# Modulated hybrid block: depthwise convolution, pooling, bidirectional SSD, gated FFN

A Trainium2 kernel in Tile, and a series of changes to it. Each change is traced through the code, then its result is given.

The kernel keeps 512 tokens of 1024 channels as eight [128, 512] tiles; four `ada_block` calls turn `cct` into shift and scale columns, and `make_h` writes the modulated input as high and low float32r halves in `hh`. The weights of `load_unit` come through `load_raw` on `nc.sync` into three `wr` slots, are split by ScalarE and VectorE into `whi` and `wlo`, and `mm3` adds three TensorE products per 128-row block in PSUM. Generators for the 31-tap convolution, the layer norm, the context branch and the SSD scan are advanced by `pump` between `win_tile` calls, so their instructions are interleaved in the code order. The pooling and convolution results meet in `mrg` in DRAM, `g0d` keeps the gate of the SSD result there, and the output projection, the FFN and the final norm follow. Recorded read and write dependencies order the engines, and each tag hands out its slots in the order in which the code first writes its tiles.

## The inputs

The reference program's inputs, by name, type and shape:

~~~text
x: float32 [1, 512, 1024]
c: float32 [1, 1024]
ctx: float32 [1, 256, 1024]
c_ctx: float32 [1024]
w_ada: float32 [1, 1024, 6144]
b_ada: float32 [1, 6144]
norm1_g: float32 [1, 1024]
norm2_g: float32 [1, 1024]
w_in: float32 [1, 1024, 7968]
ssd_conv_w: float32 [1, 5, 1536]
ssd_conv_b: float32 [1, 1536]
ssd_a_log: float32 [1, 2, 16]
ssd_dt_bias: float32 [1, 2, 16]
ssd_d: float32 [1, 16]
ssd_norm_g: float32 [1, 1024]
ssd_w_out: float32 [1, 1024, 1024]
cv_dw_w: float32 [1, 31, 768]
cv_dw_b: float32 [1, 768]
cv_ln_g: float32 [1, 768]
cv_ln_b: float32 [1, 768]
cv_w_out: float32 [1, 768, 1024]
pool_w: float32 [1, 4, 192, 256]
pool_scale: float32 [1, 1024]
w_out: float32 [1, 1024, 1024]
ffn_w_gate: float32 [1, 1024, 2816]
ffn_w_up: float32 [1, 1024, 2816]
ffn_w_down: float32 [1, 2816, 1024]
final_g: float32 [1024]
~~~

## The kernel

This version passes the check below.

~~~python
from collections import deque
from contextlib import ExitStack
import concourse.bass as bass
import concourse.tile as tile
from concourse import mybir
from concourse._compat import with_exitstack
F32 = mybir.dt.float32
F32R = mybir.dt.float32r
AF = mybir.ActivationFunctionType
ALU = mybir.AluOpType
P = 128
T = 512
TC = 256
KT = 8
EPS = 1e-6
NFF = 22
VEC_FIELDS = [
    ("b_ada", 48),
    ("norm1_g", 8),
    ("norm2_g", 8),
    ("final_g", 8),
    ("conv_b", 12),
    ("conv_w", 60),
    ("dw_b", 6),
    ("dw_w", 186),
    ("ln_g", 6),
    ("ln_b", 6),
    ("pool_s", 8),
    ("ssd_g", 8),
    ("rowmask", 4),
]
VEC_OFF = {}
_o = 0
for _n, _w in VEC_FIELDS:
    VEC_OFF[_n] = _o
    _o += _w
NVEC = _o
@with_exitstack
def hybrid_block(ctx, tc, x, cx, cck, cc, wad0, wada, vec, prm, cst, inv, onehot, win, wdt, wcv, wpl, wso, wout, wgu, wdn, out):
    nc = tc.nc
    V = nc.vector
    S = nc.scalar
    PE = nc.tensor
    per = ctx.enter_context(tc.tile_pool(name="per", bufs=1))
    psum = ctx.enter_context(tc.tile_pool(name="psum", bufs=1, space=bass.MemoryType.PSUM))
    dram = ctx.enter_context(tc.tile_pool(name="dram", bufs=1, space=bass.MemoryType.DRAM))
    uid = [0]
    def nm(s):
        uid[0] += 1
        return f"{s}_{uid[0]}"
    def pt(pool, shape, tag, bufs, dt=F32):
        return pool.tile(shape, dt, tag=tag, name=nm(tag), bufs=bufs)
    def mmp():
        return pt(psum, [P, T], "mm", 3)
    def psp():
        return pt(psum, [P, T], "ps", 4)
    def tmp():
        return pt(per, [P, T], "tmp", 4)
    def ldt():
        return pt(per, [P, T], "ld", 3)
    vec_t = per.tile([P, NVEC], F32, tag="vec", name="vec_t")
    nc.sync.dma_start(vec_t, vec)
    def vc(field, i, n=1):
        o = VEC_OFF[field] + i
        return vec_t[:, o : o + n]
    cst_t = per.tile([P, 5, P], F32, tag="cst", name="cst_t")
    ident, u_inc, l_inc, s_gt, s_lt = (cst_t[:, i, :] for i in range(5))
    inv_t = per.tile([P, 6, 8], F32, tag="inv", name="inv_t")
    prm_t = per.tile([P, 80], F32, tag="prm", name="prm_t")
    ones_t = {}
    for key, val in (("1024", 1.0 / 1024), ("768", 1.0 / 768), ("512", 1.0 / 512), ("1", 1.0)):
        ones_t[key] = per.tile([P, P], F32, tag="ones" + key, name="ones" + key)
        V.memset(ones_t[key], val)
    eps_t = per.tile([P, 1], F32, tag="eps", name="eps_t")
    V.memset(eps_t, EPS)
    mod_l = per.tile([P, 48], F32, tag="modl", name="mod_l")
    mod_c = per.tile([P, 16], F32, tag="modc", name="mod_c")
    m1_l = per.tile([P, 8], F32, tag="m1l", name="m1_l")
    m1_c = per.tile([P, 8], F32, tag="m1c", name="m1_c")
    m2_l = per.tile([P, 8], F32, tag="m2l", name="m2_l")
    neg = per.tile([P, 22], F32, tag="neg", name="neg")
    lng_n, ssg_n, fin_n = neg[:, 0:6], neg[:, 6:14], neg[:, 14:22]
    def load_raw(src, n):
        raw = pt(per, [P, 1024], "wr", 3)
        nc.sync.dma_start(raw[:, :n], src)
        return raw
    def load_unit(src, n=1024):
        raw = load_raw(src, n)
        with tc.high_priority():
            hi = pt(per, [P, 1024], "whi", 3, F32R)
            lo = pt(per, [P, 1024], "wlo", 3, F32R)
            S.copy(hi[:, :n], raw[:, :n])
            V.tensor_tensor(lo[:, :n], raw[:, :n], hi[:, :n], ALU.subtract)
        return hi, lo
    def split(dst_hi, dst_lo, src):
        S.copy(dst_hi, src)
        V.tensor_tensor(dst_lo, src, dst_hi, ALU.subtract)
    def mm3(o, w, col, rhs, first, last):
        hi, lo = w
        rh, rl = rhs
        PE.matmul(o, hi[:, col : col + P], rh, start=first, stop=False)
        PE.matmul(o, hi[:, col : col + P], rl, start=False, stop=False)
        PE.matmul(o, lo[:, col : col + P], rh, start=False, stop=last)
    def rnorm(ms, n, r):
        y0 = tmp()[:, :n]
        S.activation(y0, ms, AF.Abs_reciprocal_sqrt, bias=eps_t)
        a = tmp()[:, :n]
        V.tensor_tensor(a, y0, y0, ALU.mult)
        V.scalar_tensor_tensor(a, ms, EPS, a, ALU.add, ALU.mult)
        V.scalar_tensor_tensor(r, a, 3.0, y0, ALU.subtract, ALU.mult)
    def ada(idx, sil, dst, di, src):
        raw = load_raw(src, 1024)
        V.tensor_tensor_reduce(
            raw, raw, sil, 1.0, vc("b_ada", idx), ALU.mult, ALU.add, dst[:, di : di + 1]
        )
    def mod_scale(dst, t, scale_col, g_col):
        V.scalar_tensor_tensor(dst[:, t : t + 1], scale_col, 1.0, g_col, ALU.add, ALU.mult)
        V.tensor_scalar(dst[:, t : t + 1], dst[:, t : t + 1], -0.5, None, ALU.mult)
    def sq_acc(acc, src, first, n):
        if first:
            S.activation(acc[:, :n], src, AF.Square)
        else:
            q = tmp()[:, :n]
            S.activation(q, src, AF.Square)
            V.tensor_tensor(acc[:, :n], acc[:, :n], q, ALU.add)
    ph1 = ExitStack()
    f1 = ph1.enter_context(tc.tile_pool(name="f1", bufs=1))
    def slot_a():
        return pt(f1, [P, 4, T], "A", 2)
    def slot_b(dt=F32R):
        return pt(f1, [P, T], "B", 12, dt)
    def slot_h(shape):
        return pt(f1, shape, "H", 2)
    def slot_v(shape=None, dt=F32):
        return pt(f1, shape or [P, T], "V", 6, dt)
    def slot_x(shape):
        return pt(per, shape, "X", 1)
    hh = []
    for t in range(KT):
        hh.append((pt(per, [P, T], "hh", 8, F32R), pt(per, [P, T], "hl", 8, F32R)))
    cct = per.tile([P, KT, 2], F32, tag="cct", name="cct")
    nc.sync.dma_start(cct, cck)
    S.activation(cct, cct, AF.Silu)
    xs = []
    for t in range(KT):
        xt = slot_b(F32)
        nc.sync.dma_start(xt, x[:, t, :])
        xs.append(xt)
    V.tensor_scalar(lng_n, vc("ln_g", 0, 6), -0.5, None, ALU.mult)
    V.tensor_scalar(ssg_n, vc("ssd_g", 0, 8), -0.5, None, ALU.mult)
    V.tensor_scalar(fin_n, vc("final_g", 0, 8), -0.5, None, ALU.mult)
    def norm_sum(tiles, n):
        acc = pt(per, [P, T], "sum", 1)
        for t, xt in enumerate(tiles):
            sq_acc(acc, xt, t == 0, n)
        ms = psp()[:, :n]
        PE.matmul(ms, ones_t["1024"], acc[:, :n], start=True, stop=True)
        r = acc[:, :n]
        rnorm(ms, n, r)
        return r
    def make_h(xt, r, n, m1, s1, hi, lo):
        u = tmp()[:, :n]
        V.tensor_tensor(u, xt, r, ALU.mult)
        f = tmp()[:, :n]
        S.activation(f, u, AF.Identity, bias=s1, scale=m1)
        split(hi, lo, f)
    def ada_load(i):
        if i in (4, 5):
            raw = xraw[:, i - 4]
        else:
            raw = slot_a() if i % 2 == 0 else slot_h([P, 4, T])
        nc.sync.dma_start(raw, wad0[i])
        return raw
    def ada_block(blk, raws):
        o = psp()[0:2, :]
        for hf in range(2):
            for k in range(4):
                PE.matmul(o, cct[:, 4 * hf + k, :], raws[hf][:, k, :], start=hf + k == 0, stop=hf + k == 4)
        sb = tmp()[0:2, :]
        S.copy(sb, o)
        tp = psp()
        for q in range(4):
            PE.transpose(tp[:, 2 * q : 2 * q + 2], sb[:, q * P : (q + 1) * P], ident[0:2, 0:2])
        t3 = tp[:, 0:8].rearrange("p (q c) -> p q c", c=2)
        bi = blk * 4
        V.tensor_tensor(mod_l[:, bi : bi + 4], t3[:, :, 0], vc("b_ada", bi, 4), ALU.add)
        V.tensor_tensor(mod_c[:, bi : bi + 4], t3[:, :, 1], vc("b_ada", bi, 4), ALU.add)
    r = norm_sum(xs, T)
    xraw = slot_x([P, 2, 4, T])
    for half in range(2):
        for i, blk in enumerate((2 + half, half)):
            raws = [ada_load(4 * half + 2 * i + hf) for hf in range(2)]
            if half + i == 0:
                nc.sync.dma_start(cst_t, cst)
            ada_block(blk, raws)
        hs = slice(4 * half, 4 * half + 4)
        ss = slice(8 + 4 * half, 12 + 4 * half)
        for m1, mod in ((m1_l, mod_l), (m1_c, mod_c)):
            V.scalar_tensor_tensor(m1[:, hs], mod[:, ss], 1.0, vc("norm1_g", 4 * half, 4), ALU.add, ALU.mult)
            V.tensor_scalar(m1[:, hs], m1[:, hs], -0.5, None, ALU.mult)
        for t in range(4 * half, 4 * half + 4):
            make_h(xs[t], r, T, m1_l[:, t : t + 1], mod_l[:, t : t + 1], *hh[t])
        if half == 0:
            pre = [load_unit(win[i]) for i in range(3)]
    nc.sync.dma_start(inv_t, inv)
    nc.sync.dma_start(prm_t, prm)
    bg = deque()
    def add_bg(name, gen):
        bg.append((name, gen))
    def pump(us):
        while us > 0 and bg:
            try:
                us -= next(bg[0][1])
            except StopIteration:
                bg.popleft()
    def need(name):
        while any(b[0] == name for b in bg):
            pump(0.1)
    def win_tile(i):
        w = pre.pop(0) if pre else load_unit(win[i])
        o = mmp()
        for k in range(KT):
            mm3(o, w, k * P, hh[k], k == 0, k == KT - 1)
        return o
    acc_cv = [slot_a(), slot_a()]
    def acv(j):
        return acc_cv[j // 3][:, j % 3, :]
    def conv31(j, pad):
        accs = [acv(2 * j + e).rearrange("p (r w) -> p r w", w=64) for e in range(2)]
        for e in range(2):
            i = 2 * j + e
            S.activation(
                accs[e], pad[:, e, :, 0:64], AF.Identity, bias=vc("dw_b", i), scale=vc("dw_w", i * 31)
            )
        for k in range(1, 31):
            for e in range(2):
                i = 2 * j + e
                V.scalar_tensor_tensor(
                    accs[e], pad[:, e, :, k : k + 64], vc("dw_w", i * 31 + k), accs[e], ALU.mult, ALU.add
                )
            yield 1.33
    def ln_gen(res):
        mu = psp()
        for j in range(6):
            PE.matmul(mu, ones_t["768"], acv(j), start=j == 0, stop=j == 5)
        acc = pt(per, [P, T], "sum", 1)
        for j in range(6):
            V.tensor_tensor(acv(j), acv(j), mu, ALU.subtract)
            sq_acc(acc, acv(j), j == 0, T)
            yield 1.2
        var = psp()
        PE.matmul(var, ones_t["768"], acc, start=True, stop=True)
        r = acc
        rnorm(var, T, r)
        yield 1.9
        for j in range(6):
            V.tensor_tensor(acv(j), acv(j), r, ALU.mult)
            S.activation(acv(j), acv(j), AF.Silu, bias=vc("ln_b", j), scale=lng_n[:, j : j + 1])
            hi, lo = slot_b(), slot_b()
            split(hi, lo, acv(j))
            res.append((hi, lo))
            yield 1.2
    iw = 0
    for j in range(3):
        pad = slot_h([P, 2, 8, 94])
        nc.gpsimd.memset(pad[:, :, :, 0:15], 0.0)
        nc.gpsimd.memset(pad[:, :, :, 79:94], 0.0)
        for e in range(2):
            ob = win_tile(iw)
            sg = tmp()
            S.activation(sg, ob, AF.Sigmoid)
            pump(3.5)
            oa = win_tile(iw + 1)
            iw += 2
            V.tensor_tensor(
                pad[:, e, :, 15:79],
                oa.rearrange("p (r w) -> p r w", w=64),
                sg.rearrange("p (r w) -> p r w", w=64),
                ALU.mult,
            )
            pump(3.0)
        add_bg("conv31", conv31(j, pad))
    cvy = []
    add_bg("ln", ln_gen(cvy))
    def pool_tile(i, o, res):
        pad = pt(per, [P, 1024], "wr", 3).rearrange("p (r w) -> p r w", w=64)
        nc.gpsimd.memset(pad[:, 0:4, :], 0.0)
        nc.gpsimd.memset(pad[:, 12:16, :], 0.0)
        u = o.rearrange("p (r w) -> p r w", w=64)
        S.copy(pad[:, 4:12, :], u)
        dst = tmp()
        d3 = dst.rearrange("p (r w) -> p r w", w=64)
        def shift_add(r0, r1, d):
            V.tensor_tensor(pad[:, r0:r1, :], pad[:, r0:r1, :], pad[:, r0 + d : r1 + d, :], ALU.add)
        def put(sl, src):
            n = sl.stop - sl.start
            V.tensor_tensor(d3[sl], src, inv_t[sl, i, :].unsqueeze(2).to_broadcast([n, 8, 64]), ALU.mult)
        full, low, high = slice(0, P), slice(0, 64), slice(64, P)
        if i == 0:
            shift_add(3, 11, 1)
            put(full, pad[:, 3:11, :])
        elif i == 1:
            shift_add(2, 12, 1)
            put(low, pad[low, 3:11, :])
            shift_add(2, 10, 2)
            put(high, pad[high, 2:10, :])
        elif i == 2:
            shift_add(2, 12, 1)
            shift_add(2, 10, 2)
            put(full, pad[:, 2:10, :])
        elif i == 5:
            shift_add(4, 8, 4)
            shift_add(4, 6, 2)
            shift_add(4, 5, 1)
            put(full, pad[:, 4:5, :].to_broadcast([P, 8, 64]))
        else:
            shift_add(0, 14, 1)
            shift_add(0, 12, 2)
            shift_add(0, 8, 4)
            if i == 3:
                put(full, pad[:, 0:8, :])
            else:
                put(low, pad[low, 0:8, :])
                put(high, pad[high, 4:5, :].to_broadcast([64, 8, 64]))
        V.tensor_tensor(d3, d3, u, ALU.subtract)
        hi, lo = slot_b(), slot_b()
        split(hi, lo, dst)
        res.append((hi, lo))
    mrg = dram.tile([P, KT, T], F32, name="mrg")
    g0d = dram.tile([P, KT, T], F32, name="g0d")
    ltd = dram.tile([2, P, T], F32, name="ltd")
    hc = []
    def ctx_gen():
        xc = slot_x([P, KT, TC])
        nc.sync.dma_start(xc, cx)
        xs_c = [xc[:, t, :] for t in range(KT)]
        r = norm_sum(xs_c, TC)
        yield 6.0
        for t in range(KT):
            h = pt(f1, [P, 2, TC], "B", 12, F32R)
            make_h(xs_c[t], r, TC, m1_c[:, t : t + 1], mod_c[:, t : t + 1], h[:, 0, :], h[:, 1, :])
            hc.append((h[:, 0, :], h[:, 1, :]))
            yield 1.3
    plp = []
    for half in range(2):
        for i in range(3 * half, 3 * half + 3):
            o = win_tile(iw)
            iw += 1
            pool_tile(i, o, plp)
            pump(0.5)
        if half == 0:
            add_bg("ctx", ctx_gen())
            bg.rotate(1)
        pw = load_unit(wpl[half])
        for m in range(4 * half, 4 * half + 4):
            o = win_tile(iw)
            iw += 1
            sg = tmp()
            S.activation(sg, o, AF.Sigmoid)
            g = m // 2
            oy = mmp()
            for q, kt in enumerate(((0, 1), (1, 2), (3, 4), (4, 5))[g]):
                col = ((g % 2) * 2 + q) * 256 + (m % 2) * P
                mm3(oy, pw, col, plp[kt], q == 0, q == 1)
            gp = tmp()
            V.scalar_tensor_tensor(gp, oy, vc("pool_s", m), sg, ALU.mult, ALU.mult)
            nc.sync.dma_start(mrg[:, m, :], gp)
            pump(4.0)
    need("ctx")
    w = load_unit(wdt)
    o = mmp()
    oc = psp()
    for k in range(KT):
        mm3(o, w, k * P, hh[k], k == 0, k == KT - 1)
    for k in range(KT):
        mm3(oc[:, :TC], w, k * P, hc[k], k == 0, k == KT - 1)
    dts = f1.tile([P, 6, 32], F32, tag="dts", name="dts")
    dte = f1.tile([P, 14, 32], F32, tag="dte", name="dte")
    wdec = f1.tile([P, 6, 32], F32, tag="wdec", name="wdec")
    dta = f1.tile([P, 6, 32], F32, tag="dta", name="dta")
    ea = f1.tile([P, 32], F32, tag="ea", name="ea")
    lt = [f1.tile([P, T], F32R, tag=f"lt{d}", name=f"lt{d}") for d in range(2)]
    rt = f1.tile([P, T], F32R, tag="rt", name="rt")
    rs = f1.tile([P, T], F32, tag="rs", name="rs")
    nc.sync.dma_start(rs, onehot)
    dtr = tmp()
    S.copy(dtr[0:32, :], o[0:32, :])
    dtrc = tmp()
    S.copy(dtrc[0:32, :TC], oc[0:32, :TC])
    pst = psp()
    for z in range(6):
        src = dtr[0:32, z * P : (z + 1) * P] if z < 4 else dtrc[0:32, (z - 4) * P : (z - 3) * P]
        PE.transpose(pst[:, z * 32 : (z + 1) * 32], src, ident[0:32, 0:32])
    def dt_gen():
        n = 192
        v = slot_v()[:, :n]
        V.tensor_tensor(
            v.rearrange("p (z c) -> p z c", c=32),
            pst[:, :n].rearrange("p (z c) -> p z c", c=32),
            prm_t[:, 0:32].unsqueeze(1).to_broadcast([P, 6, 32]),
            ALU.add,
        )
        e = slot_v()[:, :n]
        S.activation(e, v, AF.Abs)
        S.activation(e, e, AF.Exp, scale=-1.0)
        q = slot_v()[:, :n]
        V.tensor_scalar(q, e, 2.0, None, ALU.add)
        V.reciprocal(q, q)
        V.tensor_tensor(e, e, q, ALU.mult)
        yield 2.5
        t2 = slot_v()[:, :n]
        V.tensor_tensor(t2, e, e, ALU.mult)
        V.tensor_scalar(q, t2, 1.0 / 19, None, ALU.mult)
        for c in (17, 15, 13, 11, 9, 7, 5, 3):
            V.scalar_tensor_tensor(q, q, 1.0 / c, t2, ALU.add, ALU.mult)
        V.scalar_tensor_tensor(q, q, 1.0, e, ALU.add, ALU.mult)
        V.tensor_scalar(v, v, 0.0, None, ALU.max)
        dflat = dts.rearrange("p z c -> p (z c)")
        V.scalar_tensor_tensor(dflat, q, 2.0, v, ALU.mult, ALU.add)
        yield 4.0
        S.activation(ea, prm_t[:, 32:64], AF.Exp)
        a = dta
        V.scalar_tensor_tensor(a, dts, -1.0, ea.unsqueeze(1).to_broadcast([P, 6, 32]), ALU.mult, ALU.mult)
        pc = psp()
        p3 = pc[:, :448].rearrange("p (z c) -> p z c", c=32)
        for d, (inc, st) in enumerate(((u_inc, s_gt), (l_inc, s_lt))):
            hs = slice(16 * d, 16 * d + 16)
            PE.matmul(p3[:, 0:4, hs], inc, a[:, 0:4, hs], start=True, stop=True)
            PE.matmul(p3[:, 4:8, hs], st, a[:, 0:4, hs], start=True, stop=True)
            far = 0 if d == 0 else 1
            near = 1 - far
            PE.matmul(p3[:, 8 + near, hs], st, a[:, 4 + near, hs], start=True, stop=True)
            PE.matmul(p3[:, 8 + far, hs], st, a[:, 4 + far, hs], start=True, stop=False)
            PE.matmul(p3[:, 8 + far, hs], ones_t["1"], a[:, 4 + near, hs], start=False, stop=True)
        PE.matmul(p3[:, 10:14, :], ones_t["1"], a[:, 0:4, :], start=True, stop=True)
        S.activation(dte.rearrange("p z c -> p (z c)"), pc[:, :448], AF.Exp)
        V.tensor_tensor(wdec, dts, dte[:, 4:10, :], ALU.mult)
        yield 1.0
        for d, inc in enumerate((u_inc, l_inc)):
            ap = slot_v([P, 4, P])
            V.memset(ap, 0.0)
            a5 = a[:, 0:4, 16 * d : 16 * d + 16].rearrange("p z (u j) -> p z u j", j=4)
            ap5 = ap.rearrange("p z (u j) -> p z u j", j=32)
            for z in range(4):
                V.tensor_copy(ap5[:, z, :, 0:4], a5[:, z])
                V.tensor_copy(ap5[:, z, :, 4:8], a5[:, z])
            pl = psp()
            for z in range(4):
                PE.matmul(pl[:, z * P : (z + 1) * P], ap[:, z, :], inc, start=True, stop=True)
            hi = slot_v(dt=F32R)
            lo = slot_v(dt=F32R)
            S.copy(hi, pl)
            V.tensor_tensor(lo, pl, hi, ALU.subtract)
            hm = tmp()
            S.activation(hm, hi, AF.Identity, bias=vc("rowmask", 2 + d), scale=vc("rowmask", 0))
            V.scalar_tensor_tensor(lt[d], lo, vc("rowmask", 1), hm, ALU.mult, ALU.add)
            nc.sync.dma_start(ltd[d], lt[d].bitcast(F32))
            yield 4.0
    for _ in dt_gen():
        pass
    bt = f1.tile([P, 2, T], F32, tag="bt", name="bt")
    ct = f1.tile([P, 2, T], F32, tag="ct", name="ct")
    btok = f1.tile([P, 4, 2, P], F32, tag="btok", name="btok")
    btokc = f1.tile([P, 2, 2, P], F32, tag="btokc", name="btokc")
    state = {}
    def conv5(i, pads, dsts):
        accs = []
        for pad, n in pads:
            a = slot_v()[:, :n] if n == T else state["cacc"]
            S.activation(a, pad[:, 0:n], AF.Identity, bias=vc("conv_b", i), scale=vc("conv_w", i * 5))
            accs.append(a)
        for k in range(1, 5):
            for (pad, n), a in zip(pads, accs):
                V.scalar_tensor_tensor(a, pad[:, k : k + n], vc("conv_w", i * 5 + k), a, ALU.mult, ALU.add)
            yield 1.1
        for (pad, n), a, d in zip(pads, accs, dsts):
            S.activation(d if d is not None else a, a, AF.Silu)
        return_vals = accs
        state["acc", i] = return_vals
    def xbc_gen(i, pads):
        if i in (8, 9):
            g = i - 8
            yield from conv5(i, pads, [bt[:, g, :], None])
            bc = state.pop(("acc", i))[1]
            tp = psp()
            for z in range(4):
                PE.transpose(tp[:, z * P : (z + 1) * P], bt[:, g, z * P : (z + 1) * P], ident)
            S.copy(btok[:, :, g, :], tp.rearrange("p (z n) -> p z n", n=P))
            tp = psp()
            for z in range(2):
                PE.transpose(tp[:, z * P : (z + 1) * P], bc[:, z * P : (z + 1) * P], ident)
            S.copy(btokc[:, :, g, :], tp[:, :TC].rearrange("p (z n) -> p z n", n=P))
            yield 0.2
        elif i >= 10:
            yield from conv5(i, pads, [ct[:, i - 10, :]])
        else:
            yield from conv5(i, pads, [None, None])
            a, ac = state.pop(("acc", i))
            tp = psp()
            for z in range(4):
                PE.transpose(tp[:, z * P : (z + 1) * P], a[:, z * P : (z + 1) * P], ident)
            S.copy(state["xtok"][:, :, i * P : (i + 1) * P], tp.rearrange("p (z n) -> p z n", n=P))
            tpc = psp()
            for z in range(2):
                PE.transpose(tpc[:, z * P : (z + 1) * P], ac[:, z * P : (z + 1) * P], ident)
            xw = slot_v([P, 2, 2, P])
            for d in range(2):
                V.tensor_tensor(
                    xw[:, d, :, :].rearrange("p z (h c) -> p z h c", c=64),
                    tpc[:, :TC].rearrange("p (z h c) -> p z h c", h=2, c=64),
                    wdec[:, 4:6, 16 * d + 2 * i : 16 * d + 2 * i + 2].unsqueeze(3).to_broadcast([P, 2, 2, 64]),
                    ALU.mult,
                )
            st = psp()
            for d in range(2):
                for z in range(2):
                    PE.matmul(
                        st[:, d * P : (d + 1) * P], btokc[:, z, i // 4, :], xw[:, d, z, :], start=z == 0, stop=z == 1
                    )
            S.copy(state["pinit"][:, :, i * P : (i + 1) * P], st[:, :TC].rearrange("p (d n) -> p d n", n=P))
            yield 1.0
    state["xtok"] = slot_x([P, 4, 1024])
    state["pinit"] = None
    for i in (8, 9, 10, 11, 0, 1, 2, 3, 4, 5, 6, 7):
        lat = i >= 10
        w = load_unit(win[iw])
        iw += 1
        o = mmp()
        for k in range(KT):
            mm3(o, w, k * P, hh[k], k == 0, k == KT - 1)
        pad = slot_v([P, 516])
        V.memset(pad[:, 0:2], 0.0)
        V.memset(pad[:, 514:516], 0.0)
        S.copy(pad[:, 2:514], o)
        pads = [(pad, T)]
        if not lat:
            oc = psp()
            for k in range(KT):
                mm3(oc[:, :TC], w, k * P, hc[k], k == 0, k == KT - 1)
            padc = slot_v([P, 516])
            state["cacc"] = padc[:, 260:516]
            padc = padc[:, 0:260]
            V.memset(padc[:, 0:2], 0.0)
            V.memset(padc[:, 258:260], 0.0)
            S.copy(padc[:, 2:258], oc[:, :TC])
            pads.append((padc, TC))
        if state["pinit"] is None and i == 0:
            need("conv31")
            state["pinit"] = slot_h([P, 2, 1024])
        for _ in xbc_gen(i, pads):
            pass
        pump(1.0)
    need("ln")
    sz = [None, None]
    def z_tile(g, t):
        if sz[g] is None:
            sz[g] = slot_a()
        i = z0 + g * 4 + t
        o = win_tile(i)
        S.activation(sz[g][:, t, :], o, AF.Silu)
    def g0_tile(m):
        o = win_tile(g00 + m)
        sg = tmp()
        S.activation(sg, o, AF.Sigmoid)
        nc.sync.dma_start(g0d[:, m, :], sg)
    def g1_tile(m):
        mr = ldt()
        nc.sync.dma_start(mr, mrg[:, m, :])
        o = win_tile(g10 + m)
        sg = tmp()
        S.activation(sg, o, AF.Sigmoid)
        w = load_unit(wcv[m], 768)
        oy = mmp()
        for k in range(6):
            mm3(oy, w, k * P, cvy[k], k == 0, k == 5)
        V.tensor_tensor(sg, oy, sg, ALU.mult)
        V.tensor_tensor(mr, sg, mr, ALU.add)
        nc.sync.dma_start(mrg[:, m, :], mr)
    g10 = iw
    z0 = iw + 8
    g00 = iw + 16
    y_hl = []
    def ssd_gen(g):
        xtok = state["xtok"]
        pinit = state["pinit"]
        gs = slice(g * 512, (g + 1) * 512)
        prun = slot_h([P, 4, 512])
        def h3(ap):
            return ap.rearrange("p (h c) -> p h c", c=64)
        def bc(ap):
            return ap.unsqueeze(2).to_broadcast([P, 8, 64])
        def heads(d):
            return slice(16 * d + 8 * g, 16 * d + 8 * g + 8)
        def step(d, z, src, dst):
            xw = slot_v()
            V.tensor_tensor(h3(xw), h3(xtok[:, z, gs]), bc(wdec[:, z, heads(d)]), ALU.mult)
            sp = psp()
            PE.matmul(sp, btok[:, z, g, :], xw, start=True, stop=True)
            V.tensor_tensor(h3(dst), h3(src), bc(dte[:, 10 + z, heads(d)]), ALU.mult)
            V.tensor_tensor(dst, dst, sp, ALU.add)
        pb = {3: pinit[:, 1, gs]}
        for z in (3, 2, 1):
            pb[z - 1] = prun[:, z - 1, :]
            step(1, z, pb[z], pb[z - 1])
            yield 1.9
        pf = pinit[:, 0, gs]
        for z in range(4):
            zs = slice(z * P, (z + 1) * P)
            cb = psp()
            PE.matmul(cb[:, :P], bt[:, g, zs], ct[:, g, zs], start=True, stop=True)
            cbm = pt(f1, [P, 2, P], "cbm", 2)
            V.tensor_tensor(cbm[:, 0, :], cb[:, :P], u_inc, ALU.mult)
            V.tensor_tensor(cbm[:, 1, :], cb[:, :P], l_inc, ALU.mult)
            v = slot_v()
            yo = psp()
            PE.matmul(yo, ct[:, g, zs], pf, start=True, stop=True)
            V.tensor_tensor(h3(v), h3(yo), bc(dte[:, z, heads(0)]), ALU.mult)
            v2 = slot_v()
            yo = psp()
            PE.matmul(yo, ct[:, g, zs], pb[z], start=True, stop=True)
            V.tensor_tensor(h3(v2), h3(yo), bc(dte[:, z, heads(1)]), ALU.mult)
            V.tensor_tensor(v, v, v2, ALU.add)
            yield 2.2
            xd = slot_v()
            for h in range(8):
                S.activation(
                    xd[:, h * 64 : (h + 1) * 64],
                    xtok[:, z, g * 512 + h * 64 : g * 512 + (h + 1) * 64],
                    AF.Identity,
                    scale=prm_t[:, 64 + 8 * g + h : 65 + 8 * g + h],
                )
            V.tensor_tensor(v, v, xd, ALU.add)
            if z < 3:
                dst = prun[:, 3, :] if z % 2 == 0 else pinit[:, 0, gs]
                step(0, z, pf, dst)
                pf = dst
            yield 2.5
            for d in range(2):
                for uu in (2 * g, 2 * g + 1):
                    r0 = 32 * uu + 8 + 2 * d
                    nc.sync.dma_start(
                        rs[r0 : r0 + 2, :].rearrange("i (j l) -> i j l", l=P),
                        ltd[d, 32 * uu : 32 * uu + 8, zs].rearrange("(i j) l -> i j l", i=2),
                    )
            hs = slice(64 * g, 64 * g + 64)
            S.copy(rt[hs, :], rs[hs, :])
            y = pt(psum, [P, 4, P], "y", 1)
            for u in range(2):
                uu = 2 * g + u
                pd = []
                for d in range(2):
                    rows = slice(32 * uu, 32 * uu + 32)
                    dp = psp()
                    PE.matmul(dp, lt[d][rows, zs], rt[rows, :], start=True, stop=True)
                    pd.append(dp)
                eb = slot_v()
                S.copy(eb, pd[1])
                V.tensor_tensor(eb, pd[0], eb, ALU.min)
                S.activation(eb, eb, AF.Exp)
                gt = slot_v()
                for j in range(4):
                    h = 8 * g + 4 * u + j
                    js = slice(j * P, (j + 1) * P)
                    S.activation(gt[:, js], cbm[:, 1, :], AF.Identity, scale=dts[:, z, 16 + h : 17 + h])
                    V.scalar_tensor_tensor(
                        gt[:, js], cbm[:, 0, :], dts[:, z, h : h + 1], gt[:, js], ALU.mult, ALU.add
                    )
                V.tensor_tensor(gt, gt, eb, ALU.mult)
                for j in range(4):
                    hg = 4 * u + j
                    ps = slice(64 * (hg % 2), 64 * (hg % 2) + 64)
                    cs = slice(hg * 64, hg * 64 + 64)
                    PE.matmul(y[ps, hg // 2, :], v[:, cs], ident, start=True, stop=False)
                    PE.matmul(
                        y[ps, hg // 2, :],
                        xtok[:, z, g * 512 + hg * 64 : g * 512 + hg * 64 + 64],
                        gt[:, j * P : (j + 1) * P],
                        start=False,
                        stop=True,
                    )
                yield 2.4
            yz = sz[g][:, :, zs]
            V.tensor_tensor(yz, y, yz, ALU.mult)
            sq = slot_v([P, 4, P])
            S.activation(sq, yz, AF.Square)
            V.tensor_tensor(sq[:, 0:2, :], sq[:, 0:2, :], sq[:, 2:4, :], ALU.add)
            ms = psp()
            PE.matmul(ms[:, :P], ones_t["512"], sq[:, 0, :], start=True, stop=False)
            PE.matmul(ms[:, :P], ones_t["512"], sq[:, 1, :], start=False, stop=True)
            r = pt(f1, [P, P], "r128", 1)
            rnorm(ms[:, :P], P, r)
            V.tensor_tensor(yz, yz, r.unsqueeze(1).to_broadcast([P, 4, P]), ALU.mult)
            yield 2.4
        for t in range(4):
            hi, lo = pt(per, [P, T], "hh", 8, F32R), pt(per, [P, T], "hl", 8, F32R)
            f = sz[g][:, t, :]
            S.activation(f, f, AF.Identity, scale=ssg_n[:, 4 * g + t : 4 * g + t + 1])
            split(hi, lo, f)
            y_hl.append((hi, lo))
        yield 2.4
    for t in range(4):
        z_tile(0, t)
    add_bg("ssd0", ssd_gen(0))
    for m in range(8):
        g1_tile(m)
        pump(5.0)
    for t in range(4):
        z_tile(1, t)
        pump(4.0)
    need("ssd0")
    add_bg("ssd1", ssd_gen(1))
    for m in range(8):
        g0_tile(m)
        pump(5.0)
    need("ssd1")
    sil2 = slot_h([P, 1024])
    nc.sync.dma_start(sil2, cc[0:1, :].to_broadcast([P, 1024]))
    S.activation(sil2, sil2, AF.Silu)
    mg = []
    for m in range(8):
        mr, g0 = ldt(), ldt()
        nc.sync.dma_start(mr, mrg[:, m, :])
        nc.sync.dma_start(g0, g0d[:, m, :])
        w = load_unit(wso[m])
        o = mmp()
        for k in range(KT):
            mm3(o, w, k * P, y_hl[k], k == 0, k == KT - 1)
        V.tensor_tensor(g0, o, g0, ALU.mult)
        V.tensor_tensor(mr, g0, mr, ALU.add)
        if m < 6:
            hi, lo = slot_b(), slot_b()
        else:
            a = pt(f1, [P, 4, T], "A", 2, F32R)
            hi, lo = a[:, 0, :], a[:, 1, :]
        split(hi, lo, mr)
        mg.append((hi, lo))
        ada(16 + m, sil2, mod_l, 16 + m, wada[m])
        ada(32 + m, sil2, mod_l, 32 + m, wada[16 + m])
    x1 = slot_x([P, KT, T])
    acc = pt(per, [P, T], "sum", 1)
    for m in range(8):
        xr = ldt()
        nc.sync.dma_start(xr, x[:, m, :])
        w = load_unit(wout[m])
        o = mmp()
        for k in range(KT):
            mm3(o, w, k * P, mg[k], k == 0, k == KT - 1)
        V.scalar_tensor_tensor(x1[:, m, :], o, mod_l[:, 16 + m : 17 + m], xr, ALU.mult, ALU.add)
        sq_acc(acc, x1[:, m, :], m == 0, T)
        ada(24 + m, sil2, mod_l, 24 + m, wada[8 + m])
        mod_scale(m2_l, m, mod_l[:, 32 + m : 33 + m], vc("norm2_g", m))
        if m >= 4:
            for q in (2 * m, 2 * m + 1):
                ada(32 + q, sil2, mod_l, 32 + q, wada[16 + q])
    ph1.close()
    ms = psp()
    PE.matmul(ms, ones_t["1024"], acc, start=True, stop=True)
    r = acc
    rnorm(ms, T, r)
    f2 = ctx.enter_context(tc.tile_pool(name="f2", bufs=1))
    h2 = []
    for t in range(KT):
        hi, lo = pt(per, [P, T], "hh", 8, F32R), pt(per, [P, T], "hl", 8, F32R)
        make_h(x1[:, t, :], r, T, m2_l[:, t : t + 1], mod_l[:, 24 + t : 25 + t], hi, lo)
        h2.append((hi, lo))
    hid = []
    for i in range(NFF):
        wg = load_unit(wgu[i, :, 0:1024])
        og = mmp()
        for k in range(KT):
            mm3(og, wg, k * P, h2[k], k == 0, k == KT - 1)
        sg = tmp()
        S.activation(sg, og, AF.Silu)
        wu = load_unit(wgu[i, :, 1024:2048])
        ou = mmp()
        for k in range(KT):
            mm3(ou, wu, k * P, h2[k], k == 0, k == KT - 1)
        V.tensor_tensor(sg, ou, sg, ALU.mult)
        hi, lo = pt(f2, [P, T], "fh", NFF, F32R), pt(f2, [P, T], "fl", NFF, F32R)
        split(hi, lo, sg)
        hid.append((hi, lo))
    acc = pt(per, [P, T], "sum", 1)
    for m in range(8):
        o = mmp()
        for k0, kn in ((0, 8), (8, 8), (16, 6)):
            w = load_unit(wdn[m, :, k0 * P : (k0 + kn) * P], kn * P)
            for k in range(kn):
                mm3(o, w, k * P, hid[k0 + k], k0 + k == 0, k0 + k == NFF - 1)
        V.scalar_tensor_tensor(x1[:, m, :], o, mod_l[:, 40 + m : 41 + m], x1[:, m, :], ALU.mult, ALU.add)
        sq_acc(acc, x1[:, m, :], m == 0, T)
    ms = psp()
    PE.matmul(ms, ones_t["1024"], acc, start=True, stop=True)
    r = acc
    rnorm(ms, T, r)
    for t in range(KT):
        ot = tmp()
        V.scalar_tensor_tensor(ot, x1[:, t, :], fin_n[:, t : t + 1], r, ALU.mult, ALU.mult)
        nc.sync.dma_start(out[:, t, :], ot)
def _layout(inputs):
    import numpy as np
    f = {k: np.asarray(v) for k, v in inputs.items()}
    def ch(v):
        v = np.asarray(v).reshape(-1, P)
        return v.T
    def act(a):
        return np.ascontiguousarray(a.T.reshape(-1, P, a.shape[0]).transpose(1, 0, 2))
    def tiles(w):
        k, n = w.shape
        t = w.reshape(k // P, P, n // P, P).transpose(2, 1, 0, 3)
        return np.ascontiguousarray(t.reshape(n // P, P, k))
    d = {}
    d["x"] = act(f["x"][0])
    d["cx"] = act(f["ctx"][0])
    d["cck"] = np.ascontiguousarray(np.stack([f["c"][0], f["c_ctx"]], axis=1).reshape(KT, P, 2).transpose(1, 0, 2))
    wa = f["w_ada"][0][:, :2048].reshape(2, 4, P, 4, T).transpose(3, 0, 2, 1, 4)
    d["wad0"] = np.ascontiguousarray(wa[[2, 0, 3, 1]].reshape(8, P, 4, T))
    d["cc"] = np.ascontiguousarray(f["c"].reshape(1, 1024))
    d["wada"] = np.ascontiguousarray(f["w_ada"][0][:, 2048:].T.reshape(32, P, 1024))
    k = np.arange(P)
    rowmask = np.zeros((P, 4), np.float32)
    rowmask[:, 0] = (k % 32) < 4
    rowmask[:, 1] = ((k % 32) >= 4) & ((k % 32) < 8)
    rowmask[:, 2] = ((k % 32) >= 8) & ((k % 32) < 10)
    rowmask[:, 3] = ((k % 32) >= 10) & ((k % 32) < 12)
    cw = f["ssd_conv_w"][0].reshape(5, 12, P).transpose(2, 1, 0).reshape(P, 60)
    dw = f["cv_dw_w"][0].reshape(31, 6, P).transpose(2, 1, 0).reshape(P, 186)
    cols = [
        ch(f["b_ada"]), ch(f["norm1_g"]), ch(f["norm2_g"]), ch(f["final_g"]), ch(f["ssd_conv_b"]), cw,
        ch(f["cv_dw_b"]), dw, ch(f["cv_ln_g"]), ch(f["cv_ln_b"]), ch(f["pool_scale"]), ch(f["ssd_norm_g"]), rowmask,
    ]
    d["vec"] = np.ascontiguousarray(np.concatenate(cols, axis=1))
    row = np.concatenate([f["ssd_dt_bias"].reshape(-1), f["ssd_a_log"].reshape(-1), f["ssd_d"].reshape(-1)])
    d["prm"] = np.ascontiguousarray(np.broadcast_to(row, (P, 80)))
    kk, ll = k[:, None], k[None, :]
    d["cst"] = np.ascontiguousarray(
        np.stack([kk == ll, kk <= ll, kk >= ll, kk > ll, kk < ll], axis=1).astype(np.float32)
    )
    pos = np.arange(8)
    inv = np.zeros((P, 6, 8), np.float32)
    for i in range(6):
        for half in range(2):
            w = (2, 4, 8, 16)[(i * P + half * 64) // 192]
            lo = w // 2
            cnt = np.clip(pos - lo + w, 0, 8) - np.clip(pos - lo, 0, 8)
            inv[half * 64 : half * 64 + 64, i, :] = np.float32(1.0) / cnt.astype(np.float32)
    d["inv"] = inv
    oh = np.zeros((P, 4, P), np.float32)
    for u in range(4):
        for j in range(4):
            oh[32 * u + j, j, :] = -1.0
            oh[32 * u + 4 + j, j, :] = -1.0
    d["onehot"] = oh.reshape(P, 512)
    wt = f["w_in"][0]
    cv = 2592
    order = []
    for i in range(6):
        order += [cv + 768 + i * P, cv + i * P]
    for half in range(2):
        order += [4128 + i * P for i in range(3 * half, 3 * half + 3)]
        order += [4896 + 2048 + i * P for i in range(4 * half, 4 * half + 4)]
    order += [1024 + i * P for i in (8, 9, 10, 11, 0, 1, 2, 3, 4, 5, 6, 7)]
    order += [4896 + 1024 + i * P for i in range(8)]
    order += [i * P for i in range(8)]
    order += [4896 + i * P for i in range(8)]
    win = np.empty((len(order), P, 1024), np.float32)
    for i, o in enumerate(order):
        win[i] = wt[:, o : o + P].reshape(8, P, P).transpose(1, 0, 2).reshape(P, 1024)
    d["win"] = win
    d["wdt"] = np.ascontiguousarray(wt[:, 2560:2688].reshape(8, P, P).transpose(1, 0, 2).reshape(P, 1024))
    d["wcv"] = tiles(f["cv_w_out"][0])
    pw = f["pool_w"][0]
    wpl = np.zeros((2, P, 4, 256), np.float32)
    for g in range(4):
        full = np.zeros((2, P, 256), np.float32)
        if g % 2 == 0:
            full.reshape(256, 256)[:192] = pw[g]
        else:
            full.reshape(256, 256)[64:] = pw[g]
        for q in range(2):
            wpl[g // 2, :, (g % 2) * 2 + q, :] = full[q]
    d["wpl"] = wpl.reshape(2, P, 1024)
    d["wso"] = tiles(f["ssd_w_out"][0])
    d["wout"] = tiles(f["w_out"][0])
    d["wgu"] = np.ascontiguousarray(np.concatenate([tiles(f["ffn_w_gate"][0]), tiles(f["ffn_w_up"][0])], axis=2))
    d["wdn"] = tiles(f["ffn_w_down"][0])
    return d
_ORDER = [
    "x", "cx", "cck", "cc", "wad0", "wada", "vec", "prm", "cst", "inv", "onehot", "win", "wdt", "wcv", "wpl", "wso", "wout", "wgu", "wdn",
]
def kernel(**inputs):
    import numpy as np
    import concourse.bacc as bacc
    from concourse.bass_utils import run_bass_kernel_spmd
    d = _layout(inputs)
    nc = bacc.Bacc("TRN2", target_bir_lowering=False, num_devices=1)
    arrays, args = {}, []
    for name in _ORDER:
        a = np.ascontiguousarray(d[name])
        arrays[f"in_{name}_dram"] = a
        args.append(
            nc.dram_tensor(f"in_{name}_dram", a.shape, mybir.dt.from_np(a.dtype), kind="ExternalInput").ap()
        )
    args.append(nc.dram_tensor("out_0_dram", (P, KT, T), F32, kind="ExternalOutput").ap())
    with tile.TileContext(nc) as tc:
        hybrid_block(tc, *args)
    r = run_bass_kernel_spmd(nc, [arrays], core_ids=[0])
    o = np.asarray(r.results[0]["out_0_dram"])
    return np.ascontiguousarray(o.transpose(2, 1, 0).reshape(1, T, 1024))
~~~

## The check

Each version is built for the chip and then run in the instruction-level simulator with its race detector on. The run must end, and the outputs must be finite and agree with the reference within bounds. A version can fail by a data race (a PSUM bank conflict among them), a semaphore race, a deadlock, NaN or inf, wrong values, a read of memory that it has not written, or a refusal by the build. The simulator fills memory that was never written with NaN and refuses most reads of bytes that still belong to an earlier tile. Tile gives a tile its slot at its first write; tiles of one tag take their slots in the order in which the code first writes them, while other ready work may be reordered; a deadlock over slots is found when the kernel is built.

## Change 1, to the kernel above

~~~diff
--- before.py
+++ after.py
@@ -59,7 +59,7 @@
     def ldt():
         return pt(per, [P, T], "ld", 3)
     vec_t = per.tile([P, NVEC], F32, tag="vec", name="vec_t")
-    nc.sync.dma_start(vec_t, vec)
+    nc.scalar.dma_start(vec_t, vec)
     def vc(field, i, n=1):
         o = VEC_OFF[field] + i
         return vec_t[:, o : o + n]
@@ -138,14 +138,17 @@
     hh = []
     for t in range(KT):
         hh.append((pt(per, [P, T], "hh", 8, F32R), pt(per, [P, T], "hl", 8, F32R)))
+    nc.scalar.dma_start(cst_t, cst)
     cct = per.tile([P, KT, 2], F32, tag="cct", name="cct")
-    nc.sync.dma_start(cct, cck)
-    S.activation(cct, cct, AF.Silu)
+    nc.scalar.dma_start(cct, cck)
     xs = []
     for t in range(KT):
         xt = slot_b(F32)
-        nc.sync.dma_start(xt, x[:, t, :])
+        nc.scalar.dma_start(xt, x[:, t, :])
         xs.append(xt)
+    S.activation(cct, cct, AF.Silu)
+    nc.scalar.dma_start(inv_t, inv)
+    nc.scalar.dma_start(prm_t, prm)
     V.tensor_scalar(lng_n, vc("ln_g", 0, 6), -0.5, None, ALU.mult)
     V.tensor_scalar(ssg_n, vc("ssd_g", 0, 8), -0.5, None, ALU.mult)
     V.tensor_scalar(fin_n, vc("final_g", 0, 8), -0.5, None, ALU.mult)
@@ -164,18 +167,13 @@
         f = tmp()[:, :n]
         S.activation(f, u, AF.Identity, bias=s1, scale=m1)
         split(hi, lo, f)
-    def ada_load(i):
-        if i in (4, 5):
-            raw = xraw[:, i - 4]
-        else:
-            raw = slot_a() if i % 2 == 0 else slot_h([P, 4, T])
-        nc.sync.dma_start(raw, wad0[i])
-        return raw
-    def ada_block(blk, raws):
+    def ada_block(blk):
         o = psp()[0:2, :]
         for hf in range(2):
+            raw = slot_a() if hf == 0 else slot_h([P, 4, T])
+            nc.sync.dma_start(raw, wad0[blk, :, 4 * hf : 4 * hf + 4, :])
             for k in range(4):
-                PE.matmul(o, cct[:, 4 * hf + k, :], raws[hf][:, k, :], start=hf + k == 0, stop=hf + k == 4)
+                PE.matmul(o, cct[:, 4 * hf + k, :], raw[:, k, :], start=hf + k == 0, stop=hf + k == 4)
         sb = tmp()[0:2, :]
         S.copy(sb, o)
         tp = psp()
@@ -186,13 +184,9 @@
         V.tensor_tensor(mod_l[:, bi : bi + 4], t3[:, :, 0], vc("b_ada", bi, 4), ALU.add)
         V.tensor_tensor(mod_c[:, bi : bi + 4], t3[:, :, 1], vc("b_ada", bi, 4), ALU.add)
     r = norm_sum(xs, T)
-    xraw = slot_x([P, 2, 4, T])
     for half in range(2):
-        for i, blk in enumerate((2 + half, half)):
-            raws = [ada_load(4 * half + 2 * i + hf) for hf in range(2)]
-            if half + i == 0:
-                nc.sync.dma_start(cst_t, cst)
-            ada_block(blk, raws)
+        ada_block(2 + half)
+        ada_block(half)
         hs = slice(4 * half, 4 * half + 4)
         ss = slice(8 + 4 * half, 12 + 4 * half)
         for m1, mod in ((m1_l, mod_l), (m1_c, mod_c)):
@@ -200,10 +194,6 @@
             V.tensor_scalar(m1[:, hs], m1[:, hs], -0.5, None, ALU.mult)
         for t in range(4 * half, 4 * half + 4):
             make_h(xs[t], r, T, m1_l[:, t : t + 1], mod_l[:, t : t + 1], *hh[t])
-        if half == 0:
-            pre = [load_unit(win[i]) for i in range(3)]
-    nc.sync.dma_start(inv_t, inv)
-    nc.sync.dma_start(prm_t, prm)
     bg = deque()
     def add_bg(name, gen):
         bg.append((name, gen))
@@ -217,7 +207,7 @@
         while any(b[0] == name for b in bg):
             pump(0.1)
     def win_tile(i):
-        w = pre.pop(0) if pre else load_unit(win[i])
+        w = load_unit(win[i])
         o = mmp()
         for k in range(KT):
             mm3(o, w, k * P, hh[k], k == 0, k == KT - 1)
@@ -812,8 +802,7 @@
     d["x"] = act(f["x"][0])
     d["cx"] = act(f["ctx"][0])
     d["cck"] = np.ascontiguousarray(np.stack([f["c"][0], f["c_ctx"]], axis=1).reshape(KT, P, 2).transpose(1, 0, 2))
-    wa = f["w_ada"][0][:, :2048].reshape(2, 4, P, 4, T).transpose(3, 0, 2, 1, 4)
-    d["wad0"] = np.ascontiguousarray(wa[[2, 0, 3, 1]].reshape(8, P, 4, T))
+    d["wad0"] = np.ascontiguousarray(f["w_ada"][0][:, :2048].reshape(KT, P, 4, T).transpose(2, 1, 0, 3))
     d["cc"] = np.ascontiguousarray(f["c"].reshape(1, 1024))
     d["wada"] = np.ascontiguousarray(f["w_ada"][0][:, 2048:].T.reshape(32, P, 1024))
     k = np.arange(P)
~~~

The change moves the start-up loads of `vec_t`, `cst_t`, `cct`, `x`, `inv_t` and `prm_t` to `nc.scalar`, drops `xraw` and the `pre` preload, and has `ada_block` load its own `raw` from a re-laid `wad0`. Two things are to be checked: whether `wad0[blk, :, 4 * hf : 4 * hf + 4, :]` matches the new `_layout`, and whether `slot_a` and `slot_h` tiles are freed in time for all four `ada_block` calls.

`d["wad0"]` now reshapes the 2048 columns to `(KT, P, 4, T)` and transposes by `(2, 1, 0, 3)`, so `[blk, p, k, t]` is weight row 128k + p, column 512·blk + t. The slice for `hf` yields k from 4·hf to 4·hf + 3, and `raw[:, k, :]` meets `cct[:, 4 * hf + k, :]`, which holds the same rows. Blocks run as 2, 0, 3, 1, so each half has its four scale and four shift columns before `m1` and `make_h` read them. The indices match.

Each call takes one `A` and one `H` tile, with two slots per tag. The third call's loads therefore wait for the eight matmuls of the first. Those need `cct`, with its one Silu, and a `ps` bank; the banks empty through `S.copy(sb, o)`, the transposes with `ident`, and adds that read `vec_t`. `vec_t`, `cst_t`, `cct` and the eight `x` tiles are loaded on `nc.scalar` into fresh slots. Nothing that frees a raw stands behind the waiting load on `nc.sync`. `inv_t` and `prm_t` each keep one load ahead of their readers.

Verdict: it passes the check.

Result: the version passed the check.

## Change 2, to the kernel above

~~~diff
--- before.py
+++ after.py
@@ -144,8 +144,11 @@
     xs = []
     for t in range(KT):
         xt = slot_b(F32)
-        nc.sync.dma_start(xt, x[:, t, :])
+        nc.scalar.dma_start(xt, x[:, t, :])
         xs.append(xt)
+    S.activation(cct, cct, AF.Silu)
+    nc.scalar.dma_start(inv_t, inv)
+    nc.scalar.dma_start(prm_t, prm)
     V.tensor_scalar(lng_n, vc("ln_g", 0, 6), -0.5, None, ALU.mult)
     V.tensor_scalar(ssg_n, vc("ssd_g", 0, 8), -0.5, None, ALU.mult)
     V.tensor_scalar(fin_n, vc("final_g", 0, 8), -0.5, None, ALU.mult)
~~~

The change issues the `x` loads from `nc.scalar` and adds, after them, an `AF.Silu` activation on `cct` and loads of `inv_t` and `prm_t`, keeping the existing lines for all three. Two things are to be checked: whether every write of `inv_t` and `prm_t` is ordered before their readers with the same data, and whether `cct` holds exactly one Silu of `cck` when `ada_block` reads it.

`nc.sync.dma_start(inv_t, inv)` and `nc.sync.dma_start(prm_t, prm)` still stand after the `half` loop, and the added `nc.scalar` loads come earlier in the code. Each pair writes one whole tile from the same DRAM tensor. The readers, `put` in `pool_tile`, `dt_gen` and `ssd_gen`, come after both. The write-after-write and read-after-write dependencies put the second load behind the first and the readers behind the second, so this place holds.

`S.activation(cct, cct, AF.Silu)` already follows `nc.sync.dma_start(cct, cck)`. The diff adds the same in-place line after the `x` loop, with no reload of `cct` between. The second activation depends on the first and reads its output, so the matmuls of `ada_block` read Silu(Silu(c)). For c = 1 that is 0.493 where 0.731 is meant.

All four blocks use this `cct`, for both `mod_l[:, 0:16]` and `mod_c[:, 0:16]`. Every `hh` and `hc` tile is then built from a wrong shift and scale. `sil2` is loaded from `cc` with one Silu and corrects nothing. The output is finite and wrong.

Verdict: it gives wrong values.

Result: the version gave wrong values.

~~~text
output 0 (1, 512, 1024): relative error 1.716e-01 (under 2e-2 is asked for); farthest at (0, 476, 486): 290.09442138671875 for 489.1734313964844
~~~

## Change 3, on top of change 1

~~~diff
--- before.py
+++ after.py
@@ -85,8 +85,8 @@
         nc.sync.dma_start(raw[:, :n], src)
         return raw
     def load_unit(src, n=1024):
-        raw = load_raw(src, n)
         with tc.high_priority():
+            raw = load_raw(src, n)
             hi = pt(per, [P, 1024], "whi", 3, F32R)
             lo = pt(per, [P, 1024], "wlo", 3, F32R)
             S.copy(hi[:, :n], raw[:, :n])
~~~

The change moves the `load_raw` call of `load_unit` inside `tc.high_priority()`, so that the weight DMA is scheduled at the same priority as its split. Two things are to be checked: whether the three `wr` slots shared by `load_raw` and the `pad` of `pool_tile` can always be released in first-write order, and whether no raised load on `nc.sync` waits for a slot whose release needs a DMA queued behind it.

A `raw` leaves `wr` after `S.copy(hi[:, :n], raw[:, :n])` and the subtraction into `lo`; those need one of three `whi` and `wlo` slots, which earlier `mm3` matmuls return. In a pool step the first writes in `wr` are the `raw` of `win_tile(iw)`, then `pad` by `nc.gpsimd.memset`, then the next `raw`. `pad` needs `o`, computed from the `raw` before it, and leaves with `put`. The raws of `ada` need `sil2`, whose `H` slot returns from `ssd_gen(1)`, which uses only units loaded earlier. Every holder waits on earlier units, and priority does not change the order within a tag.

Loads of `win[0]` to `win[2]` find empty slots, and `win[3]` to `win[5]` need only the first three splits, which have fresh `whi` and `wlo`. `win[6]` needs matmuls on all eight `hh` tiles, hence every `wad0` load. Its DMA is its tile's first write, so without a slot it is not ready and the `wad0` loads go ahead. They wait only for matmuls fed by `cct` from `nc.scalar` and by earlier `wad0` loads.

Verdict: it passes the check.

Result: the version passed the check.

## Change 4, to the kernel above

~~~diff
--- before.py
+++ after.py
@@ -189,10 +189,9 @@
     xraw = slot_x([P, 2, 4, T])
     for half in range(2):
         for i, blk in enumerate((2 + half, half)):
-            raws = [ada_load(4 * half + 2 * i + hf) for hf in range(2)]
+            ada_block(blk, [ada_load(4 * half + 2 * i + hf) for hf in range(2)])
             if half + i == 0:
                 nc.sync.dma_start(cst_t, cst)
-            ada_block(blk, raws)
         hs = slice(4 * half, 4 * half + 4)
         ss = slice(8 + 4 * half, 12 + 4 * half)
         for m1, mod in ((m1_l, mod_l), (m1_c, mod_c)):
~~~

The change passes the `ada_load` results straight to `ada_block`, so the load of `cst_t` now follows the first `ada_block` call in the code. Two things are to be checked: whether each raw tile passed to `ada_block` holds the `wad0` entry of its `blk`, and whether `cst_t` has been written when the transposes of every `ada_block` call read `ident`.

`_layout` orders `wad0` by `wa[[2, 0, 3, 1]]`, so entries 0 and 1 belong to block 2, 2 and 3 to block 0, 4 and 5 to block 3, and 6 and 7 to block 1. The list in the call is evaluated before `ada_block` starts, with index `4 * half + 2 * i + hf`, while `blk` runs 2, 0, 3, 1. Each call receives the two halves of its own block, so this place holds.

`cst_t` has one load in the kernel, `nc.sync.dma_start(cst_t, cst)`, and `ident` is `cst_t[:, 0, :]`. For `half = 0`, `i = 0` the code now calls `ada_block(2, ...)` first. Its four `PE.transpose` calls read `ident[0:2, 0:2]` when no write of `cst_t` precedes them. Dependencies follow code order, so the load becomes a write after those reads and must wait for them.

The transposes of block 2 therefore read unwritten bytes of `cst_t`; the three later calls come after the load. Whatever those bytes hold would go into columns 8 to 11 of `mod_l` and `mod_c`.

Verdict: it reads memory that it has not written, or goes out of bounds.

Result: the version read memory that it had not written, or went out of bounds.

~~~text
RuntimeError: Attempt to read data for sbuf tensor cst_t_65 (id: 7) accessed memory that's uninitialized
~~~

## Change 5, to the kernel above

~~~diff
--- before.py
+++ after.py
@@ -640,7 +640,7 @@
                     r0 = 32 * uu + 8 + 2 * d
                     nc.sync.dma_start(
                         rs[r0 : r0 + 2, :].rearrange("i (j l) -> i j l", l=P),
-                        ltd[d, 32 * uu : 32 * uu + 8, zs].rearrange("(i j) l -> i j l", i=2),
+                        lt[d][32 * uu : 32 * uu + 8, zs].bitcast(F32).rearrange("(i j) l -> i j l", i=2),
                     )
             hs = slice(64 * g, 64 * g + 64)
             S.copy(rt[hs, :], rs[hs, :])
@@ -687,14 +687,14 @@
             ms = psp()
             PE.matmul(ms[:, :P], ones_t["512"], sq[:, 0, :], start=True, stop=False)
             PE.matmul(ms[:, :P], ones_t["512"], sq[:, 1, :], start=False, stop=True)
-            r = pt(f1, [P, P], "r128", 1)
+            r = pt(f1, [P, P], "r128", 2)
             rnorm(ms[:, :P], P, r)
             V.tensor_tensor(yz, yz, r.unsqueeze(1).to_broadcast([P, 4, P]), ALU.mult)
             yield 2.4
         for t in range(4):
             hi, lo = pt(per, [P, T], "hh", 8, F32R), pt(per, [P, T], "hl", 8, F32R)
-            f = sz[g][:, t, :]
-            S.activation(f, f, AF.Identity, scale=ssg_n[:, 4 * g + t : 4 * g + t + 1])
+            f = tmp()
+            S.activation(f, sz[g][:, t, :], AF.Identity, scale=ssg_n[:, 4 * g + t : 4 * g + t + 1])
             split(hi, lo, f)
             y_hl.append((hi, lo))
         yield 2.4
@@ -718,7 +718,7 @@
     S.activation(sil2, sil2, AF.Silu)
     mg = []
     for m in range(8):
-        mr, g0 = ldt(), ldt()
+        mr, g0 = tmp(), tmp()
         nc.sync.dma_start(mr, mrg[:, m, :])
         nc.sync.dma_start(g0, g0d[:, m, :])
         w = load_unit(wso[m])
~~~

The change fills `rs` directly from `lt[d]` instead of `ltd`, gives `r128` two buffers, and takes `f` in `ssd_gen` and `mr`, `g0` in the `wso` loop from `tmp()`. Two things are to be checked: whether the four `tmp` slots serve these users without a circular wait, and whether the source pattern rearranged as `"(i j) l -> i j l"` on `lt[d]` reads the intended eight partitions.

The last loop of `ssd_gen(0)` writes four `f` tiles from `tmp()`, and `need("ssd0")` ensures that they stand in code order before the first `g0_tile`. They take all four `tmp` slots. Each `f` leaves only after `split(hi, lo, f)`, whose `hi` needs an `hh` slot. All eight `hh` slots hold the modulated input, which every `win_tile` through `g0_tile(7)` still reads. `z_tile(1, t)` uses no `tmp`, but `g0_tile(0)` needs one for `sg` and finds none. The outputs of `g0_tile(0)` to `g0_tile(2)` then fill the three `mm` slots, and the matmuls of `g0_tile(3)` cannot start. So `hh` is never released, `split` never runs, and `tmp` is never released: the circle is closed.

The new `rs` source names eight partitions, four high rows for `i = 0` and four low rows for `i = 1`, but its `j` dimension steps whole SBUF partitions. By the Trainium skill, "DMA: Bandwidth & Descriptors", the partition comes from dim 0 alone, so a chip would fetch other bytes. The slot circle already stops the build.

Verdict: it deadlocks.

Result: the version deadlocked.

~~~text
DeadlockException: Deadlock detected!
Tile ld_924_5300 (needed by I-5301, InstDMACopy from kernel.py::743) is waiting for a slot of tag 'ld' of pool 'per' (bufs=3); all of that tag's slots are held by ld_904_5176, ld_910_5216, ld_917_5258.
Tile hh_645_3923 (needed by I-3927, InstTensorCopy from kernel.py::96) is waiting for a slot of tag 'hh' of pool 'per' (bufs=8); all of that tag's slots are held by hh_11_97, hh_13_99, hh_15_101, hh_1_87, hh_3_89, hh_5_91, hh_7_93, hh_9_95.
Tile tmp_678_4107 (needed by I-4108, InstActivation from kernel.py::564) is waiting for a slot of tag 'tmp' of pool 'per' (bufs=4); all of that tag's slots are held by tmp_647_3925, tmp_650_3931, tmp_653_3937, tmp_656_3943.
[cut]
~~~
